# A change to a kernel

A Trainium2 kernel in Tile. Each change is traced through the code before it is run; then its result is given, and at the end why.

## The inputs

From the reference program:

~~~python
D_MODEL = 1024
BATCH = 1
SEQ = 512
DEPTH = 1
MEM_LEN = 256
N_BRANCH = 3
MIX_W = D_MODEL // 2
CONV_K = 3
SB_HEADS = 8
SB_HEAD_DIM = MIX_W // SB_HEADS
SB_BLOCK = 128
RET_HEADS = 4
RET_HEAD_DIM = MIX_W // RET_HEADS
RET_CHUNK = 128
XA_HEADS = 4
XA_HEAD_DIM = D_MODEL // XA_HEADS
D_FF = 4 * D_MODEL
ROPE_BASE = 10000.0
EPS = 1e-6
SPLIT_POINTS = tuple(MIX_W * i for i in range(1, 11))
IN_COLS = 10 * MIX_W + N_BRANCH * D_MODEL
kernel_name = "hybrid_gated_conv_stickbreak_retention_block"
_drawn_inputs = setup_inputs
def setup_inputs(seed: int = 0) -> dict:
    key = jax.random.key(seed)
    ks = jax.random.split(key, 20)
    f32 = jnp.float32
    def nrm(k, shape, scale):
        return jax.random.normal(k, shape, f32) * scale
    return {
        "x": nrm(ks[0], (BATCH, SEQ, D_MODEL), 1.0),
        "mem": nrm(ks[1], (BATCH, MEM_LEN, D_MODEL), 1.0),
        "norm_mix_g": 1.0 + nrm(ks[2], (DEPTH, D_MODEL), 0.02),
        "w_in": nrm(ks[3], (DEPTH, D_MODEL, IN_COLS), D_MODEL ** -0.5),
        "b_gate": nrm(ks[4], (DEPTH, N_BRANCH, D_MODEL), 0.02),
        "conv_w": nrm(ks[5], (DEPTH, CONV_K, MIX_W), CONV_K ** -0.5),
        "conv_b": nrm(ks[6], (DEPTH, MIX_W), 0.02),
        "ret_norm_g": 1.0 + nrm(ks[7], (DEPTH, MIX_W), 0.02),
        "w_branch": nrm(ks[8], (DEPTH, N_BRANCH, MIX_W, D_MODEL), MIX_W ** -0.5),
        "w_o": nrm(ks[9], (DEPTH, D_MODEL, D_MODEL), D_MODEL ** -0.5),
        "norm_xa_g": 1.0 + nrm(ks[10], (DEPTH, D_MODEL), 0.02),
        "norm_mem_g": 1.0 + nrm(ks[11], (DEPTH, D_MODEL), 0.02),
        "w_xq": nrm(ks[12], (DEPTH, D_MODEL, D_MODEL), D_MODEL ** -0.5),
        "w_xkv": nrm(ks[13], (DEPTH, D_MODEL, 2 * D_MODEL), D_MODEL ** -0.5),
        "w_xo": nrm(ks[14], (DEPTH, D_MODEL, D_MODEL), D_MODEL ** -0.5),
        "norm_mlp_g": 1.0 + nrm(ks[15], (DEPTH, D_MODEL), 0.02),
        "w_up": nrm(ks[16], (DEPTH, D_MODEL, D_FF), D_MODEL ** -0.5),
        "w_down": nrm(ks[17], (DEPTH, D_FF, D_MODEL), D_FF ** -0.5),
        "final_g": 1.0 + nrm(ks[18], (D_MODEL,), 0.02),
    }
def setup_inputs(seed=0):
    import zlib
    import numpy as np
    out = dict(_drawn_inputs(seed))
    spreads = {}
    factors = {'b_gate': 8.0,
     'conv_b': 5.815,
     'ret_norm_g': 8.0,
     'norm_xa_g': 8.0,
     'norm_mem_g': 8.0,
     'norm_mlp_g': 9.959,
     'final_g': 8.51}
    for name, (base, spread) in spreads.items():
        noise = np.random.default_rng([zlib.crc32(name.encode()), seed]).standard_normal(out[name].shape)
        drawn = base * np.exp(spread * noise) if base else spread * noise
        out[name] = __import__('jax').numpy.asarray(drawn.astype(out[name].dtype))
    for name, factor in factors.items():
        out[name] = (out[name] * factor).astype(out[name].dtype)
    return out
~~~

## The kernel

This version passes the check below.

~~~python
from contextlib import ExitStack
import numpy as np
import concourse.bass as bass
import concourse.tile as tile
from concourse import mybir
from concourse.masks import make_identity
from concourse._compat import with_exitstack
F32 = mybir.dt.float32
F32R = mybir.dt.float32r
AF = mybir.ActivationFunctionType
ALU = mybir.AluOpType
P = 128
T = 512
D = 1024
KT = D // P
NT = T // P
MEM = 256
W = 512
SBH, SBD = 8, 64
RH, RD = 4, 128
XH, XD = 4, 256
FF = 4096
EPS = 1e-6
CW = 1024
C_BG, C_CW, C_CB, C_RG = 0, 24, 36, 40
C_N = 44
UNITS, SCRS = 31, 12
RAWS, WBUFS, AHEAD = 3, 5, 1
@with_exitstack
def trunk_kernel(ctx: ExitStack, tc: tile.TileContext, x, mem, par, rot, dqd, kdec, g_mix, g_xa, g_mem, g_mlp,
                 g_fin, w_in, w_br, w_o, w_xq, w_xk, w_xv, w_xo, w_up, w_down, out):
    nc = tc.nc
    te, act, dve, pool = nc.tensor, nc.scalar, nc.vector, nc.gpsimd
    const = ctx.enter_context(tc.tile_pool(name="const", bufs=1))
    wpool = ctx.enter_context(tc.tile_pool(name="wpool", bufs=1))
    upool = ctx.enter_context(tc.tile_pool(name="upool", bufs=1))
    spool = ctx.enter_context(tc.tile_pool(name="spool", bufs=1))
    small = ctx.enter_context(tc.tile_pool(name="small", bufs=4))
    psum = ctx.enter_context(tc.tile_pool(name="psum", bufs=4, space=bass.MemoryType.PSUM))
    def unit(name, shape=(P, 2, 512), dt=F32R):
        return upool.tile(list(shape), dt, name=name, tag="u", bufs=UNITS)
    def scr(name, shape=(P, 512), dt=F32):
        return spool.tile(list(shape), dt, name=name, tag="s", bufs=SCRS)
    def mmps(name="mm"):
        return psum.tile([P, 512], F32, name=name, tag="mm", bufs=4)
    def atps(name="at"):
        return psum.tile([P, 512], F32, name=name, tag="at", bufs=4)
    class Split:
        def __init__(self, name, n, cols=512):
            self.per = 1024 // cols
            self.n, self.cols = n, cols
            self.h = [unit(name + "_h", (P, self.per, cols)) for _ in range(n // self.per)]
            self.l = [unit(name + "_l", (P, self.per, cols)) for _ in range(n // self.per)]
        def __call__(self, k):
            return self.h[k // self.per][:, k % self.per, :], self.l[k // self.per][:, k % self.per, :]
        def span(self, k, n, sl):
            assert k % self.per + n <= self.per
            u, o = k // self.per, k % self.per
            return self.h[u][:, o:o + n, sl], self.l[u][:, o:o + n, sl]
    ident = const.tile([P, P], F32, name="ident")
    make_identity(nc, ident)
    half = const.tile([P, 4], F32, name="half")
    pool.memset(half, -0.5)
    ones = const.tile([P, 512], F32, name="ones")
    pool.memset(ones, 1.0)
    prm = const.tile([P, C_N], F32, name="prm")
    kdt = const.tile([P, RH], F32, name="kdt")
    def load_g(g, eng=None):
        g_bc = unit("g_bc", (P, D), F32)
        (eng or act).dma_start(out=g_bc, in_=g.rearrange("(o d) -> o d", o=1).broadcast_to([P, D]))
        return g_bc
    def load_x():
        xs = [unit("x", (P, D), F32) for _ in range(NT)]
        for t in range(NT):
            act.dma_start(out=xs[t], in_=x[t * P:(t + 1) * P, :])
        return xs
    class Stream:
        def __init__(self, keys):
            self.keys = keys
            self.raw, self.parts = {}, {}
            self.nd = self.ns = 0
        def load(self, n):
            while self.nd < min(n, len(self.keys)):
                raw = wpool.tile([P, CW], F32, name="w_raw", bufs=RAWS)
                t, c = self.keys[self.nd]
                nc.sync.dma_start(out=raw, in_=t[c])
                self.raw[self.nd] = raw
                self.nd += 1
        def pump(self, i, ahead):
            while self.ns < min(len(self.keys), i + ahead):
                self.load(self.ns + RAWS)
                raw = self.raw.pop(self.ns)
                wh = wpool.tile([P, CW], F32R, name="w_hi", bufs=WBUFS)
                wl = wpool.tile([P, CW], F32R, name="w_lo", bufs=WBUFS)
                act.copy(out=wh, in_=raw)
                dve.tensor_tensor(out=wl, in0=raw, in1=wh.bitcast(F32), op=ALU.subtract)
                self.parts[self.ns] = (wh, wl)
                self.ns += 1
    plan = []
    def item(fn, *chunks):
        plan.append((chunks, fn))
    def capture(build):
        n = len(plan)
        build()
        got = plan[n:]
        del plan[n:]
        return got
    def run_plan():
        keys, index = [], {}
        for chunks, _ in plan:
            for t, c in chunks:
                k = (t.tensor.name, c)
                if k not in index:
                    index[k] = len(keys)
                    keys.append((t, c))
        st = S["stream"] = Stream(keys)
        done = 0
        for chunks, fn in plan:
            if chunks:
                ids = [index[(t.tensor.name, c)] for t, c in chunks]
                new = max(done, max(ids) + 1)
                st.pump(new, AHEAD)
                done = new
                fn(*[st.parts[i] for i in ids])
            else:
                fn()
        plan.clear()
    def split(hi, lo, src):
        act.copy(out=hi, in_=src)
        dve.tensor_tensor(out=lo, in0=src, in1=hi.bitcast(F32), op=ALU.subtract)
    def split_scaled(hi, lo, src, s):
        act.activation(out=hi, in_=src, func=AF.Copy, scale=s)
        dve.scalar_tensor_tensor(out=lo, in0=src, scalar=s, in1=hi.bitcast(F32),
                                 op0=ALU.mult, op1=ALU.subtract)
    def mm3(ps, lh, ll, rh, rl, first, last):
        te.matmul(ps, lh, rh, start=first, stop=False)
        te.matmul(ps, lh, rl, start=False, stop=False)
        te.matmul(ps, ll, rh, start=False, stop=last)
    def wv(w, a):
        return [t.rearrange("p (a b) -> p a b", a=a) for t in w]
    def proj_t(ps, w, a, sl=slice(None), nk=8, c0=0):
        wh, wl = wv(w, nk)
        for k in range(nk):
            ah, al = a(k)
            mm3(ps, wh[:, k, c0:c0 + P], wl[:, k, c0:c0 + P], ah[:, sl], al[:, sl], k == 0, k == nk - 1)
    def proj_m(ps, ws, a, t, k0, nk):
        for i, w in enumerate(ws):
            wh, wl = wv(w, 2)
            for j in range(2):
                k = k0 + 2 * i + j
                ah, al = a(k)
                sl = slice(t * P, (t + 1) * P)
                mm3(ps, ah[:, sl], al[:, sl], wh[:, j, :], wl[:, j, :], k == 0, k == nk - 1)
    def items_m(src, c0, a, done, nt=NT, tok_outer=False):
        chunks = [(src, c0 + i) for i in range(4)]
        if tok_outer:
            pss = {}
            for t in range(nt):
                def mm(*ws, t=t):
                    pss[t] = mmps()
                    proj_m(pss[t], ws, a(), t, 0, 8)
                item(mm, *chunks)
                item(lambda t=t: done(t, pss[t]))
        else:
            pss = []
            for i in range(4):
                def fn(w, i=i):
                    if i == 0:
                        pss.extend(mmps() for _ in range(nt))
                    for t in range(nt):
                        proj_m(pss[t], [w], a(), t, 2 * i, 8)
                        if i == 3:
                            done(t, pss[t])
                item(fn, chunks[i])
    def rstd_of(ms, n):
        r = small.tile([P, n], F32, name="rstd")
        pool.tensor_tensor(out=r, in0=ms, in1=half[:, :n], op=ALU.pow)
        return r
    def sumsq(src, c, ss, dst):
        cs = slice(c * 512, (c + 1) * 512)
        act.activation(out=dst[:, cs], in_=src[:, cs], func=AF.Square, accum_out=ss[:, c:c + 1])
    def norm_rstd(ss):
        ms = small.tile([P, 1], F32, name="ms")
        dve.scalar_tensor_tensor(out=ms, in0=ss[:, 1:2], scalar=1.0 / D, in1=ss[:, 0:1],
                                 op0=ALU.mult, op1=ALU.add)
        return rstd_of(ms, 1)
    def norm_begin(key, src):
        S["xn", key] = unit("xn", (P, D), F32)
        S["ss", key] = small.tile([P, 2], F32, name="ss", bufs=6)
        ss = S["ss", key]
        sumsq(src, 0, ss, S["xn", key])
        dve.tensor_scalar(out=ss[:, 0:1], in0=ss[:, 0:1], scalar1=1.0 / D, scalar2=EPS,
                          op0=ALU.mult, op1=ALU.add)
    def norm_end(key, src, g_bc):
        xn, ss = S["xn", key], S.pop(("ss", key))
        sumsq(src, 1, ss, xn)
        r = norm_rstd(ss)
        dve.scalar_tensor_tensor(out=xn, in0=src, scalar=r, in1=g_bc, op0=ALU.mult, op1=ALU.mult)
    def norm_T(key, dst, t):
        xn = S.pop(("xn", key))
        for g in range(2):
            ps = atps()
            for k in range(4):
                c = g * 4 + k
                te.transpose(ps[:, k * P:(k + 1) * P], xn[:, c * P:(c + 1) * P], ident)
            pv = ps.rearrange("p (a b) -> p a b", a=4)
            for o in range(0, 4, dst.per):
                hi, lo = dst.span(g * 4 + o, dst.per, slice(t * P, (t + 1) * P))
                split(hi, lo, pv[:, o:o + dst.per, :])
    S = {}
    def first_loads():
        xs = S["xs"] = [unit("x", (P, D), F32) for _ in range(NT)]
        ld = lambda t: nc.sync.dma_start(out=xs[t], in_=x[t * P:(t + 1) * P, :])
        st = S["stream"]
        ld(0)
        S["g"] = load_g(g_mix, nc.sync)
        act.preload_act_table_set("natural_log_exp_and_others")
        st.load(2)
        ld(1)
        st.load(3)
        ld(2)
        ld(3)
        act.dma_start(out=prm, in_=par)
        act.dma_start(out=kdt, in_=kdec)
        S["hT"] = Split("hT", KT)
    def norm_x0(t):
        norm_begin(t, S["xs"][t])
        norm_end(t, S["xs"][t], S["g"])
    hT = lambda: S["hT"]
    item(first_loads)
    item(lambda: norm_x0(0))
    item(lambda: norm_T(0, S["hT"], 0))
    def item_t(fn, src, c, a=hT, sl=slice(None)):
        def go(w):
            ps = mmps()
            proj_t(ps[:, sl], w, a(), sl)
            fn(ps)
        item(go, (src, c))
    sec = lambda i: 4 * i
    def sv_alloc():
        S["v"] = [unit("sb_v", (P, 2, 4, 2 * SBD)) for _ in range(4)]
    def sv_done(t, ps):
        for i in range(2):
            dst = S["v"][2 * i + t // 2][:, t % 2]
            split(dst[:, :, 0:SBD], dst[:, :, SBD:2 * SBD],
                  ps[:, i * 256:(i + 1) * 256].rearrange("p (a d) -> p a d", a=4))
    item(sv_alloc)
    sv = capture(lambda: items_m(w_in, sec(5), hT, sv_done, tok_outer=True))
    for t in range(NT):
        plan.append(sv[2 * t])
        if t < NT - 1:
            item(lambda t=t: norm_x0(t + 1))
        plan.append(sv[2 * t + 1])
        if t < NT - 1:
            item(lambda t=t: norm_T(t + 1, S["hT"], t + 1))
    def sq_done(m):
        def fn(ps):
            q = S["sq", m] = unit("sb_q")
            split_scaled(q[:, 0, :], q[:, 1, :], ps, SBD ** -0.5)
        return fn
    def sk_done(m):
        def fn(ps):
            k = S["sk", m] = unit("sb_k")
            split(k[:, 0, :], k[:, 1, :], ps)
        return fn
    def diag(ap):
        pool.affine_select(out=ap, in_=ap, pattern=[[-1, P]], base=0, channel_multiplier=1,
                           compare_op=ALU.is_gt, fill=0.0)
    def sb_scores(hd, tb):
        hp, e = divmod(hd, 2)
        q, k = S["sq", hp], S["sk", hp]
        rows = slice(64 * e, 64 * e + 64)
        s = (tb + 1) * P
        tsl = slice(tb * P, s)
        z = atps("z")
        mm3(z[:, :s], q[rows, 0, tsl], q[rows, 1, tsl], k[rows, 0, :s], k[rows, 1, :s], True, True)
        e1 = scr("sb_e")
        act.activation(out=e1[:, :s], in_=z[:, :s], func=AF.Abs)
        act.activation(out=e1[:, :s], in_=e1[:, :s], func=AF.Exp, scale=-1.0)
        act.activation(out=e1[:, :s], in_=e1[:, :s], func=AF.Ln, bias=1.0)
        dve.scalar_tensor_tensor(out=e1[:, :s], in0=z[:, :s], scalar=0.0, in1=e1[:, :s],
                                 op0=ALU.max, op1=ALU.add)
        diag(e1[:, tsl])
        suf = scr("sb_suf")
        dve.tensor_tensor_scan(out=suf[:, :s][:, ::-1], data0=ones[:, :s], data1=e1[:, :s][:, ::-1],
                               initial=0.0, op0=ALU.mult, op1=ALU.add)
        dve.tensor_tensor(out=suf[:, :s], in0=z[:, :s], in1=suf[:, :s], op=ALU.subtract)
        act.activation(out=suf[:, :s], in_=suf[:, :s], func=AF.Exp)
        diag(suf[:, tsl])
        S["a", hd, tb] = suf
    def sb_transpose(hd, tb):
        a = S.pop(("a", hd, tb))
        n = tb + 1
        aps = atps("aT")
        for sb in range(n):
            te.transpose(aps[:, sb * P:(sb + 1) * P], a[:, sb * P:(sb + 1) * P], ident)
        src = aps[:, :n * P].rearrange("p (a b) -> p a b", b=P)
        if tb == 0:
            S["aT", hd, 0] = unit("sb_a0", (P, 2, 4, P))
        if tb == 2:
            S["aT", hd, 1] = [unit("sb_a1", (P, 8, P)) for _ in range(2)]
        if tb < 2:
            u = S["aT", hd, 0]
            hi, lo = u[:, 0], u[:, 1]
            o = tb
        else:
            hi, lo = S["aT", hd, 1]
            o = 3 * (tb - 2)
        split(hi[:, o:o + n, :], lo[:, o:o + n, :], src)
    def sb_out(hd, tp):
        if tp == 0:
            S["o", hd] = atps("o")
        o = S["o", hd]
        hl = S.pop(("aT", hd, tp))
        hl = [hl[:, 0], hl[:, 1]] if tp == 0 else hl
        ostart = [0, 1] if tp == 0 else [0, 3]
        nblk = 1 if tp == 0 else 3
        for sb in range(nblk + 1):
            vv = S["v"][2 * (hd // 4) + sb // 2][:, sb % 2, hd % 4, :]
            for i in range(2):
                if sb < nblk:
                    step = ostart[1] - ostart[0]
                    rhs = hl[i][:, sb:sb + step + 1:step, :]
                    dst = o[:, 2 * tp * P:(2 * tp + 2) * P]
                else:
                    rhs = hl[i][:, ostart[1] + sb, :]
                    dst = o[:, (2 * tp + 1) * P:(2 * tp + 2) * P]
                te.matmul(dst, vv, rhs, start=sb == 0 and i == 0, stop=sb == nblk and i == 1,
                          skip_group_check=True)
        if tp == 1:
            hp, e = divmod(hd, 2)
            rows = slice(64 * e, 64 * e + 64)
            if e == 0:
                S["op", hp] = scr("sb_o")
            op = S["op", hp]
            act.copy(out=op[rows, :], in_=o[64:128, :])
            dve.tensor_tensor(out=op[rows, :], in0=o[0:64, :], in1=op[rows, :], op=ALU.add)
            if e == 1:
                u = S["sb", hp] = unit("sb_out")
                split(u[:, 0, :], u[:, 1, :], op)
                del S["op", hp]
            del S["o", hd]
    def branch(name):
        return lambda: (lambda k: (S[name, k][:, 0, :], S[name, k][:, 1, :]))
    def cc_done(m):
        def fn(ps):
            S["cc"] = scr("cv_c")
            act.copy(out=S["cc"], in_=ps)
        return fn
    def ch_done(m):
        def fn(ps):
            u = S["cu"] = scr("cv_u", (P, 514))
            pool.memset(u[:, 0:2], 0.0)
            dve.tensor_tensor(out=u[:, 2:514], in0=ps, in1=S["cc"], op=ALU.mult)
        return fn
    def cb_done(m):
        def fn(ps):
            u, cv = S["cu"], S["cc"]
            w_ = lambda i: prm[:, C_CW + i * 4 + m:C_CW + i * 4 + m + 1]
            dve.tensor_scalar(out=cv, in0=u[:, 0:512], scalar1=w_(0),
                              scalar2=prm[:, C_CB + m:C_CB + m + 1], op0=ALU.mult, op1=ALU.add)
            for i in (1, 2):
                dve.scalar_tensor_tensor(out=cv, in0=u[:, i:i + 512], scalar=w_(i), in1=cv,
                                         op0=ALU.mult, op1=ALU.add)
            dve.tensor_tensor(out=cv, in0=ps, in1=cv, op=ALU.mult)
            o = S["cv", m] = unit("cv_out")
            split(o[:, 0, :], o[:, 1, :], cv)
        return fn
    def ret_tables():
        S["rot"] = unit("rot", (P, 2, 512), F32)
        S["dqd"] = unit("dqd", (P, 2, RH, P), F32)
        act.dma_start(out=S["rot"], in_=rot)
        act.dma_start(out=S["dqd"], in_=dqd)
        S["rv"] = [unit("r_v", (P, 2, 512), F32) for _ in range(2)]
    def rv_done(t, ps):
        act.copy(out=S["rv"][t // 2][:, t % 2, :], in_=ps)
    def rot_done(h, i):
        def fn(ps):
            if i == 0:
                S["rqk", h] = unit("r_qk", (P, 2, 512), F32)
            dst = S["rqk", h][:, i, :]
            sw = scr("r_sw")
            act.copy(out=sw[0:64, :], in_=ps[64:128, :])
            act.copy(out=sw[64:128, :], in_=ps[0:64, :])
            pool.tensor_tensor(out=sw, in0=sw, in1=S["rot"][:, 1, :], op=ALU.mult)
            dve.tensor_tensor(out=dst, in0=ps, in1=S["rot"][:, 0, :], op=ALU.mult)
            dve.tensor_tensor(out=dst, in0=dst, in1=sw, op=ALU.add)
        return fn
    def t_item(fn, s, m):
        item_t(fn, w_in, sec(s) + m)
    t_item(sq_done(0), 3, 0)
    t_item(sk_done(0), 4, 0)
    def sqk(m):
        t_item(sq_done(m), 3, m)
        t_item(sk_done(m), 4, m)
    def conv(m):
        t_item(cc_done(m), 1, m)
        t_item(ch_done(m), 2, m)
        t_item(cb_done(m), 0, m)
    def rqk(h):
        t_item(rot_done(h, 0), 6, h)
        t_item(rot_done(h, 1), 7, h)
    def fillers():
        sqk(1), conv(0), conv(1), conv(2), sqk(2), conv(3)
        item(ret_tables)
        rqk(0), sqk(3), rqk(1), rqk(2), rqk(3)
        items_m(w_in, sec(8), hT, rv_done, tok_outer=True)
    steps = [(hd, tb) for hd in range(SBH) for tb in range(NT)]
    fill = capture(fillers)
    def dec(i, h):
        return S["dqd"][:, i, h:h + 1, :].broadcast_to([P, NT, P])
    v4 = lambda ap: ap.rearrange("p (n i) -> p n i", n=NT)
    gam = [float(1.0 - 2.0 ** (-5.0 - h)) for h in range(RH)]
    def rg_done(h):
        def fn(ps):
            sg = S["sg", h] = scr("r_sg")
            act.activation(out=sg, in_=ps, func=AF.Sigmoid)
            dve.tensor_tensor(out=sg, in0=ps, in1=sg, op=ALU.mult)
        return fn
    def ret_a(h):
        qk = S["rqk", h]
        hs = slice(h * P, (h + 1) * P)
        sc = atps("sc")
        kt_ = atps("kt")
        for n in range(NT):
            sl = slice(n * P, (n + 1) * P)
            te.matmul(sc[:, sl], qk[:, 1, sl], qk[:, 0, sl], start=True, stop=True)
            if n < NT - 1:
                te.transpose(kt_[:, sl], qk[:, 1, sl], ident)
        scT = S["scT", h] = scr("r_sc")
        dve.tensor_tensor(out=v4(scT), in0=v4(sc), in1=dec(0, h), op=ALU.mult)
        kd = scr("r_kd")
        act.activation(out=kd[:, :3 * P], in_=kt_[:, :3 * P], func=AF.Copy, scale=kdt[:, h:h + 1])
        qd = S["qd", h] = scr("r_qd")
        pool.tensor_tensor(out=v4(qd), in0=v4(qk[:, 0, :]), in1=dec(1, h), op=ALU.mult)
        kv = atps("kv")
        for n in range(NT - 1):
            sl = slice(n * P, (n + 1) * P)
            te.matmul(kv[:, sl], kd[:, sl], S["rv"][n // 2][:, n % 2, hs], start=True, stop=True)
        st = S["st", h] = scr("r_st")
        act.copy(out=st[:, 0:P], in_=kv[:, 0:P])
        for n in range(1, NT - 1):
            sl = slice(n * P, (n + 1) * P)
            dve.scalar_tensor_tensor(out=st[:, sl], in0=st[:, (n - 1) * P:n * P], scalar=gam[h] ** P,
                                     in1=kv[:, sl], op0=ALU.mult, op1=ALU.add)
    def ret_b(h):
        hs = slice(h * P, (h + 1) * P)
        o = atps("ro")
        scT, qd, st = S.pop(("scT", h)), S.pop(("qd", h)), S.pop(("st", h))
        for n in range(NT):
            sl = slice(n * P, (n + 1) * P)
            te.matmul(o[:, sl], scT[:, sl], S["rv"][n // 2][:, n % 2, hs], start=True, stop=n == 0)
            if n > 0:
                te.matmul(o[:, sl], qd[:, sl], st[:, (n - 1) * P:n * P], start=False, stop=True)
        mv = small.tile([P, NT, 2], F32, name="r_mv")
        for n in range(NT):
            bs = small.tile([P, 6], F32, name="r_bs")
            dve.bn_stats(out=bs, in_=o[:, n * P:(n + 1) * P])
            dve.bn_aggr(out=mv[:, n, :], in_=bs)
        ve = small.tile([P, NT], F32, name="r_ve")
        dve.tensor_scalar(out=ve, in0=mv[:, :, 1], scalar1=EPS, scalar2=None, op0=ALU.add)
        rs = rstd_of(ve, NT)
        on = S["on", h] = scr("r_on")
        for n in range(NT):
            sl = slice(n * P, (n + 1) * P)
            dve.tensor_scalar(out=on[:, sl], in0=o[:, sl], scalar1=mv[:, n, 0:1],
                              scalar2=rs[:, n:n + 1], op0=ALU.subtract, op1=ALU.mult)
    def ret_c(h):
        on, sg = S.pop(("on", h)), S.pop(("sg", h))
        oT = atps("roT")
        for n in range(NT):
            sl = slice(n * P, (n + 1) * P)
            te.transpose(oT[:, sl], on[:, sl], ident)
        dve.scalar_tensor_tensor(out=sg, in0=oT, scalar=prm[:, C_RG + h:C_RG + h + 1], in1=sg,
                                 op0=ALU.mult, op1=ALU.mult)
        u = S["rt", h] = unit("rt_out")
        split(u[:, 0, :], u[:, 1, :], sg)
    def gates(n, name):
        for d in range(KT):
            def fn(wg, wb, d=d):
                ps = mmps()
                proj_t(ps, wg, hT())
                gt = scr("gt")
                bcol = C_BG + n * KT + d
                act.activation(out=gt, in_=ps, func=AF.Sigmoid, bias=prm[:, bcol:bcol + 1])
                ps2 = mmps()
                proj_t(ps2, wb, branch(name)(), nk=4, c0=(d % 2) * P)
                if n == 0 and d % 2 == 0:
                    S["mg", d // 2] = unit("mg", (P, 2, 512), F32)
                m = S["mg", d // 2][:, d % 2, :]
                if n == 0:
                    dve.tensor_tensor(out=m, in0=ps2, in1=gt, op=ALU.mult)
                else:
                    dve.tensor_tensor(out=gt, in0=ps2, in1=gt, op=ALU.mult)
                    dve.tensor_tensor(out=m, in0=m, in1=gt, op=ALU.add)
                if n == 2:
                    if d == 0:
                        S["mgs"] = Split("mgs", KT)
                    hi, lo = S["mgs"](d)
                    split(hi, lo, m)
            item(fn, (w_in, 40 + n * KT + d), (w_br, n * 4 + d // 2))
    def second():
        for h in range(RH):
            t_item(rg_done(h), 9, h)
        gates(0, "cv")
    g = capture(second)
    nfill = 0
    nafter = 0
    for i in range(len(steps) + 2):
        if i < len(steps):
            item(lambda st=steps[i]: sb_scores(*st))
        else:
            plan.append(g[nafter])
            nafter += 1
        want = min(len(fill), (i + 1) * len(fill) // len(steps) + 1)
        while nfill < want:
            plan.append(fill[nfill])
            nfill += 1
        if 1 <= i <= len(steps):
            item(lambda st=steps[i - 1]: sb_transpose(*st))
        if 2 <= i:
            hd, tb = steps[i - 2]
            if tb % 2 == 1:
                item(lambda hd=hd, tb=tb: sb_out(hd, tb // 2))
    chain = [(ret_a, 0), (ret_a, 1), (ret_b, 0), (ret_b, 1), (ret_c, 0), (ret_a, 2), (ret_c, 1),
             (ret_a, 3), (ret_b, 2), (ret_b, 3), (ret_c, 2), (ret_c, 3)]
    for it, (f, h) in zip(g[nafter:] + [None] * nafter, chain):
        if it:
            plan.append(it)
        item(lambda f=f, h=h: f(h))
    def mem_norm():
        g_bc = load_g(g_mem)
        S["mT"] = Split("mT", KT, MEM)
        for t in range(2):
            m_sb = unit("m_sb", (P, D), F32)
            act.dma_start(out=m_sb, in_=mem[t * P:(t + 1) * P, :])
            norm_begin(t, m_sb)
            norm_end(t, m_sb, g_bc)
            norm_T(t, S["mT"], t)
    gates(1, "sb")
    item(mem_norm)
    gates(2, "rt")
    def add_x(c):
        def done(t, ps):
            dst = S["x"][t][:, c * 512:(c + 1) * 512]
            dve.tensor_tensor(out=dst, in0=ps, in1=dst, op=ALU.add)
        return done
    def reload_x():
        S["x"] = load_x()
    def proj_norm(src, a, g, after):
        items_m(src, 0, a, add_x(0))
        def begin():
            S["g"] = load_g(g)
            S["hT"] = Split("hT", KT)
            for t in range(NT):
                norm_begin(t, S["x"][t])
        item(begin)
        its = capture(lambda: items_m(src, 4, a, add_x(1), tok_outer=True))
        for t in range(NT):
            plan.extend(its[2 * t:2 * t + 2])
            item(lambda t=t: norm_end(t, S["x"][t], S["g"]))
            if t > 0:
                item(lambda t=t: norm_T(t - 1, S["hT"], t - 1))
        after(lambda: item(lambda: norm_T(NT - 1, S["hT"], NT - 1)))
    item(reload_x)
    def xk_alloc():
        S["kT"] = Split("xk", KT, MEM)
        S["xv"] = Split("xv", 2, D)
    item(xk_alloc)
    def xk_done(d):
        def fn(ps):
            hi, lo = S["kT"](d)
            split(hi, lo, ps[:, :MEM])
        return fn
    def xv_done(c):
        def fn(t, ps):
            hi, lo = S["xv"](t)
            cs = slice(c * 512, (c + 1) * 512)
            split(hi[:, cs], lo[:, cs], ps)
        return fn
    def kv_proj(last_T):
        for d in range(KT):
            item_t(xk_done(d), w_xk, d, a=lambda: S["mT"], sl=slice(0, MEM))
            if d == 3:
                last_T()
        items_m(w_xv, 0, lambda: S["mT"], xv_done(0), nt=2)
    proj_norm(w_o, lambda: S["mgs"], g_xa, kv_proj)
    def xq_done(d):
        def fn(ps):
            if d == 0:
                S["xq"] = Split("xq", KT)
            hi, lo = S["xq"](d)
            split_scaled(hi, lo, ps, XD ** -0.5)
        return fn
    def xa_scores(h, tp):
        sc = atps("xsc")
        for i in range(2):
            sl = slice((2 * tp + i) * P, (2 * tp + i + 1) * P)
            for k in range(2):
                d = 2 * h + k
                qh, ql = S["xq"](d)
                mm3(sc[:, i * MEM:(i + 1) * MEM], qh[:, sl], ql[:, sl], *S["kT"](d), k == 0, k == 1)
        nmx = small.tile([P, 2], F32, name="x_mx")
        dve.tensor_reduce(out=nmx, in_=sc.rearrange("p (a b) -> p a b", a=2),
                          axis=mybir.AxisListType.X, op=ALU.max)
        dve.tensor_scalar(out=nmx, in0=nmx, scalar1=-1.0, scalar2=None, op0=ALU.mult)
        p = S["xp", h, tp] = scr("x_p")
        sm = small.tile([P, 2], F32, name="x_sm")
        for i in range(2):
            act.activation(out=p[:, i * MEM:(i + 1) * MEM], in_=sc[:, i * MEM:(i + 1) * MEM],
                           func=AF.Exp, bias=nmx[:, i:i + 1], accum_out=sm[:, i:i + 1])
        dve.reciprocal(out=sm, in_=sm)
        for i in range(2):
            dve.tensor_scalar(out=p[:, i * MEM:(i + 1) * MEM], in0=p[:, i * MEM:(i + 1) * MEM],
                              scalar1=sm[:, i:i + 1], scalar2=None, op0=ALU.mult)
    def xa_transpose(h, tp):
        p = S.pop(("xp", h, tp))
        pp = atps("xpp")
        for i in range(2):
            for k in range(2):
                te.transpose(pp[:, (k * 2 + i) * P:(k * 2 + i + 1) * P],
                             p[:, i * MEM + k * P:i * MEM + (k + 1) * P], ident)
        if tp == 0:
            S["pT", h] = [unit("xpT") for _ in range(2)]
        hi, lo = S["pT", h]
        sl = slice(tp * 2 * P, (tp + 1) * 2 * P)
        split(hi[:, :, sl], lo[:, :, sl], pp.rearrange("p (a b) -> p a b", a=2))
    def xa_out(h):
        if h == 0:
            S["xo"] = Split("xo", KT)
        ph, pl = S.pop(("pT", h))
        for d in (2 * h, 2 * h + 1):
            ps = mmps()
            cs = slice(d * P, (d + 1) * P)
            for m in range(2):
                vh, vl = S["xv"](m)
                mm3(ps, vh[:, cs], vl[:, cs], ph[:, m, :], pl[:, m, :], m == 0, m == 1)
            hi, lo = S["xo"](d)
            split(hi, lo, ps)
    xv1 = capture(lambda: items_m(w_xv, 4, lambda: S["mT"], xv_done(1), nt=2))
    for i in range(KT + 4):
        if i < KT:
            item_t(xq_done(i), w_xq, i)
        else:
            plan.append(xv1[i - KT])
        h, tp = divmod(i - 2, 2)
        if 0 <= h < XH:
            item(lambda h=h, tp=tp: xa_scores(h, tp))
        h, tp = divmod(i - 3, 2)
        if 0 <= h < XH:
            item(lambda h=h, tp=tp: xa_transpose(h, tp))
            if tp == 1 and h < 2:
                item(lambda h=h: xa_out(h))
    item(lambda: xa_out(2))
    item(lambda: xa_out(3))
    def up_done(d):
        def fn(ps):
            if d == 0:
                S["u"] = Split("u", KT)
            r = scr("relu")
            act.activation(out=r, in_=ps, func=AF.Relu)
            dve.tensor_tensor(out=r, in0=r, in1=r, op=ALU.mult)
            hi, lo = S["u"](d)
            split(hi, lo, r)
        return fn
    def first_up(last_T):
        n, pss = 4, {}
        for half_ in range(2):
            for d in range(n):
                def go(w, d=d, half_=half_):
                    if half_ == 0:
                        pss[d] = mmps()
                    sl = slice(256 * half_, 256 * half_ + 256)
                    proj_t(pss[d][:, sl], w, hT(), sl)
                    if half_ == 1:
                        up_done(d)(pss[d])
                item(go, (w_up, d))
                if half_ == 0 and d == 1:
                    last_T()
        for d in range(n, KT):
            item_t(up_done(d), w_up, d)
    proj_norm(w_xo, lambda: S["xo"], g_mlp, first_up)
    for r in range(4):
        if r > 0:
            for d in range(KT):
                item_t(up_done(d), w_up, KT * r + d)
        items_m(w_down, 8 * r, lambda: S["u"], add_x(0))
        if r < 3:
            items_m(w_down, 8 * r + 4, lambda: S["u"], add_x(1))
    def final_begin():
        S["g"] = load_g(g_fin)
        for t in range(NT):
            norm_begin(t, S["x"][t])
    def final(t):
        y, ss = S["xn", t], S["ss", t]
        sumsq(S["x"][t], 1, ss, y)
        r = norm_rstd(ss)
        for c, eng in ((0, nc.sync), (1, act)):
            cs = slice(c * 512, (c + 1) * 512)
            dve.scalar_tensor_tensor(out=y[:, cs], in0=S["x"][t][:, cs], scalar=r, in1=S["g"][:, cs],
                                     op0=ALU.mult, op1=ALU.mult)
            eng.dma_start(out=out[t * P:(t + 1) * P, cs], in_=y[:, cs])
    item(final_begin)
    its = capture(lambda: items_m(w_down, 28, lambda: S["u"], add_x(1), tok_outer=True))
    for t in range(NT):
        plan.extend(its[2 * t:2 * t + 2])
        item(lambda t=t: final(t))
    run_plan()
def _tables():
    f = np.float32
    pos = np.arange(T, dtype=f)
    inv = (f(10000.0) ** (-np.arange(0, RD, 2, dtype=f) / f(RD))).astype(f)
    ang = (pos[:, None] * inv[None, :]).astype(f).astype(np.float64)
    cos, sin = np.cos(ang).T, np.sin(ang).T
    lg = np.log1p(-np.exp2(-5.0 - np.arange(RH)))
    i = np.arange(P, dtype=np.float64)
    scale = RD ** -0.5
    rel = i[None, :] - i[:, None]
    rot, dqd, kd = np.zeros((P, 2, T)), np.zeros((P, 2, RH, P)), np.zeros((P, RH))
    rot[:, 0] = np.concatenate([cos, cos], 0)
    rot[:, 1] = np.concatenate([-sin, sin], 0)
    for h in range(RH):
        dqd[:, 0, h] = np.where(rel >= 0, np.exp(np.maximum(rel, 0) * lg[h]), 0) * scale
        dqd[:, 1, h] = np.exp((i + 1) * lg[h])[None, :]
        kd[:, h] = np.exp((P - 1 - i) * lg[h]) * scale
    return rot.astype(f), dqd.astype(f), kd.astype(f)
def _pack_t(w):
    n = w.shape[1]
    return w.reshape(KT, P, n // P, P).transpose(2, 1, 0, 3).reshape(n // P, P, CW)
def _pack_m(w):
    k, n = w.shape
    return w.reshape(k // 256, 2, P, n // 512, 512).transpose(3, 0, 2, 1, 4).reshape(-1, P, CW)
def _pack_b(w):
    n = w.shape[1]
    return w.reshape(4, P, n // 256, 256).transpose(2, 1, 0, 3).reshape(n // 256, P, CW)
def _lay_out(i):
    a = {k: np.asarray(v) for k, v in i.items()}
    w_in = a["w_in"][0]
    secs = [(_pack_m if s in (5, 8) else _pack_t)(w_in[:, s * W:(s + 1) * W]) for s in range(10)]
    col = lambda v: v.reshape(-1, P).T
    par = np.concatenate([col(a["b_gate"][0]), col(a["conv_w"][0]), col(a["conv_b"][0]),
                          col(a["ret_norm_g"][0])], axis=1)
    rot, dqd, kdec = _tables()
    xkv = a["w_xkv"][0]
    return {
        "x": a["x"][0],
        "mem": a["mem"][0],
        "par": par,
        "rot": rot,
        "dqd": dqd,
        "kdec": kdec,
        "g_mix": a["norm_mix_g"][0], "g_xa": a["norm_xa_g"][0], "g_mem": a["norm_mem_g"][0],
        "g_mlp": a["norm_mlp_g"][0], "g_fin": a["final_g"],
        "w_in": np.concatenate(secs + [_pack_t(w_in[:, 10 * W:])], axis=0),
        "w_br": np.concatenate([_pack_b(a["w_branch"][0, n]) for n in range(3)], axis=0),
        "w_o": _pack_m(a["w_o"][0]),
        "w_xq": _pack_t(a["w_xq"][0]),
        "w_xk": _pack_t(xkv[:, :D]),
        "w_xv": _pack_m(xkv[:, D:]),
        "w_xo": _pack_m(a["w_xo"][0]),
        "w_up": _pack_t(a["w_up"][0]),
        "w_down": np.concatenate([_pack_m(a["w_down"][0, r * D:(r + 1) * D]) for r in range(4)], axis=0),
    }
_INS = ["x", "mem", "par", "rot", "dqd", "kdec", "g_mix", "g_xa", "g_mem", "g_mlp", "g_fin", "w_in", "w_br", "w_o",
        "w_xq", "w_xk", "w_xv", "w_xo", "w_up", "w_down"]
_OUTS = [((T, D), "float32")]
def kernel(**inputs):
    import concourse.bacc as _bacc
    from concourse.bass_utils import run_bass_kernel_spmd as _run
    laid = _lay_out(inputs)
    nc = _bacc.Bacc("TRN2", target_bir_lowering=False, num_devices=1)
    arrays, args = {}, []
    for name in _INS:
        a = np.ascontiguousarray(laid[name])
        arrays[f"in_{name}_dram"] = a
        args.append(nc.dram_tensor(f"in_{name}_dram", a.shape, mybir.dt.from_np(a.dtype), kind="ExternalInput").ap())
    for i, (shape, dtype) in enumerate(_OUTS):
        dt = mybir.dt.from_np(np.dtype(dtype))
        args.append(nc.dram_tensor(f"out_{i}_dram", shape, dt, kind="ExternalOutput").ap())
    with tile.TileContext(nc, schedule_with_timeline_sim=True) as tc:
        trunk_kernel(tc, *args)
    r = _run(nc, [arrays], core_ids=[0])
    return r.results[0]["out_0_dram"].reshape(1, T, D)
~~~

## The check

Each version is built for the chip and then run in the instruction-level simulator with its race detector on. The run must end, and the outputs must be finite and agree with the reference within bounds. A version can fail by a data race, a semaphore race, a deadlock, NaN or inf, wrong values, a read of memory that it has not written, or a refusal by the build. The simulator fills memory that was never written with NaN and refuses most reads of bytes that still belong to an earlier tile. Tile gives a tile its slot at its first write; tiles of one tag take their slots in the order in which the code first writes them, while other ready work may be reordered; a deadlock over slots is found when the kernel is built.

## Change 1, to the kernel above

~~~diff
--- before.py
+++ after.py
@@ -24,11 +24,12 @@
 CW = 1024
 C_BG, C_CW, C_CB, C_RG = 0, 24, 36, 40
 C_N = 44
-UNITS, SCRS = 31, 12
-RAWS, WBUFS, AHEAD = 3, 5, 1
+UNITS, SCRS = 28, 10
+RAWS, WBUFS, AHEAD = 3, 6, 2
+G7 = 1
 @with_exitstack
 def trunk_kernel(ctx: ExitStack, tc: tile.TileContext, x, mem, par, rot, dqd, kdec, g_mix, g_xa, g_mem, g_mlp,
-                 g_fin, w_in, w_br, w_o, w_xq, w_xk, w_xv, w_xo, w_up, w_down, out):
+                 g_fin, w_in, w_gate, w_br, w_o, w_xq, w_xk, w_xv, w_xo, w_up, w_down, out):
     nc = tc.nc
     te, act, dve, pool = nc.tensor, nc.scalar, nc.vector, nc.gpsimd
     const = ctx.enter_context(tc.tile_pool(name="const", bufs=1))
@@ -74,27 +75,69 @@
         for t in range(NT):
             act.dma_start(out=xs[t], in_=x[t * P:(t + 1) * P, :])
         return xs
+    def parts_of(src):
+        wh = wpool.tile([P, CW], F32R, name="w_hi", bufs=WBUFS)
+        wl = wpool.tile([P, CW], F32R, name="w_lo", bufs=WBUFS)
+        n = src.shape[1]
+        act.copy(out=wh[:, :n], in_=src)
+        dve.tensor_tensor(out=wl[:, :n], in0=src, in1=wh[:, :n].bitcast(F32), op=ALU.subtract)
+        return wh, wl
+    class Plain:
+        def __init__(self, t, c):
+            self.loads = [(t, c)]
+            self.steps = [lambda raw: parts_of(raw[0])]
+            self.parts = []
+        def get(self):
+            return self.parts[0]
+    class Seven:
+        def __init__(self, t, c):
+            self.loads = [(t, c), (t, c + 1)]
+            self.steps = [self.s0, self.s1, self.s2, self.s3]
+            self.parts = []
+        def combo(self, a0, a1, b0, b1):
+            x = wpool.tile([P, CW], F32, name="w_mix", bufs=2)
+            dve.tensor_tensor(out=x[:, :512], in0=a0, in1=a1, op=ALU.subtract)
+            dve.tensor_tensor(out=x[:, 512:], in0=b0, in1=x[:, :512] if b1 is None else b1, op=ALU.subtract)
+            return x
+        def s0(self, raw):
+            return parts_of(raw[0][:, :512])
+        def s1(self, raw):
+            ra, rb = raw
+            self.x1 = self.combo(ra[:, 512:], ra[:, :512], rb[:, :512], ra[:, 512:])
+            return parts_of(self.x1)
+        def s2(self, raw):
+            rb = raw[1]
+            return parts_of(self.combo(rb[:, :512], self.x1[:, :512], rb[:, 512:], None))
+        def s3(self, raw):
+            return parts_of(raw[1])
+        def get(self):
+            where = dict(B11=(0, 0), T1=(1, 0), T3=(1, 1), T2=(2, 0), T4=(2, 1), B22=(3, 0), B21=(3, 1))
+            return {n: [w[:, o * 512:(o + 1) * 512].rearrange("p (a b) -> p a b", a=4) for w in self.parts[i]]
+                    for n, (i, o) in where.items()}
     class Stream:
-        def __init__(self, keys):
-            self.keys = keys
-            self.raw, self.parts = {}, {}
+        def __init__(self, entries):
+            self.loads = [l for e in entries for l in e.loads]
+            self.steps, first = [], 0
+            for e in entries:
+                e.first = first
+                for i, st in enumerate(e.steps):
+                    self.steps.append((e, st, first + (len(e.loads) if i else 1)))
+                first += len(e.loads)
+                e.last = len(self.steps)
+            self.raw = {}
             self.nd = self.ns = 0
         def load(self, n):
-            while self.nd < min(n, len(self.keys)):
+            while self.nd < min(n, len(self.loads)):
                 raw = wpool.tile([P, CW], F32, name="w_raw", bufs=RAWS)
-                t, c = self.keys[self.nd]
+                t, c = self.loads[self.nd]
                 nc.sync.dma_start(out=raw, in_=t[c])
                 self.raw[self.nd] = raw
                 self.nd += 1
-        def pump(self, i, ahead):
-            while self.ns < min(len(self.keys), i + ahead):
-                self.load(self.ns + RAWS)
-                raw = self.raw.pop(self.ns)
-                wh = wpool.tile([P, CW], F32R, name="w_hi", bufs=WBUFS)
-                wl = wpool.tile([P, CW], F32R, name="w_lo", bufs=WBUFS)
-                act.copy(out=wh, in_=raw)
-                dve.tensor_tensor(out=wl, in0=raw, in1=wh.bitcast(F32), op=ALU.subtract)
-                self.parts[self.ns] = (wh, wl)
+        def pump(self, n):
+            while self.ns < min(len(self.steps), n):
+                e, fn, need = self.steps[self.ns]
+                self.load(max(need, e.first + RAWS))
+                e.parts.append(fn([self.raw[e.first + i] for i in range(len(e.loads)) if e.first + i in self.raw]))
                 self.ns += 1
     plan = []
     def item(fn, *chunks):
@@ -106,24 +149,21 @@
         del plan[n:]
         return got
     def run_plan():
-        keys, index = [], {}
+        entries, index = [], {}
         for chunks, _ in plan:
-            for t, c in chunks:
+            for kind, t, c in chunks:
                 k = (t.tensor.name, c)
                 if k not in index:
-                    index[k] = len(keys)
-                    keys.append((t, c))
-        st = S["stream"] = Stream(keys)
+                    index[k] = kind(t, c)
+                    entries.append(index[k])
+        st = S["stream"] = Stream(entries)
         done = 0
         for chunks, fn in plan:
-            if chunks:
-                ids = [index[(t.tensor.name, c)] for t, c in chunks]
-                new = max(done, max(ids) + 1)
-                st.pump(new, AHEAD)
-                done = new
-                fn(*[st.parts[i] for i in ids])
-            else:
-                fn()
+            es = [index[(t.tensor.name, c)] for _, t, c in chunks]
+            if es:
+                done = max([done] + [e.last for e in es])
+                st.pump(done + AHEAD)
+            fn(*[e.get() for e in es])
         plan.clear()
     def split(hi, lo, src):
         act.copy(out=hi, in_=src)
@@ -143,6 +183,54 @@
         for k in range(nk):
             ah, al = a(k)
             mm3(ps, wh[:, k, c0:c0 + P], wl[:, k, c0:c0 + P], ah[:, sl], al[:, sl], k == 0, k == nk - 1)
+    def mixes(a):
+        def block(k0, t0):
+            return [[half_[:, t0:t0 + 256] for half_ in a(k0 + k)] for k in range(4)]
+        def whole(k0, t0):
+            x = unit("mix", (P, 4, 256), F32)
+            for g in range(2):
+                hi, lo = a.span(k0 + 2 * g, 2, slice(t0, t0 + 256))
+                dve.tensor_tensor(out=x[:, 2 * g:2 * g + 2, :], in0=hi.bitcast(F32), in1=lo.bitcast(F32), op=ALU.add)
+            return x
+        def mix(x, y, op):
+            z = unit("mix", (P, 4, 256), F32)
+            dve.tensor_tensor(out=z, in0=x, in1=y, op=op)
+            h, l = unit("mix_h", (P, 4, 256)), unit("mix_l", (P, 4, 256))
+            split(h, l, z)
+            return z, [(h[:, k, :], l[:, k, :]) for k in range(4)]
+        out = dict(A11=block(0, 0), A12=block(4, 0), A22=block(4, 256))
+        a11, a21 = whole(0, 0), whole(0, 256)
+        _, out["S3"] = mix(a11, a21, ALU.subtract)
+        s1, out["S1"] = mix(a21, whole(4, 256), ALU.add)
+        s2, out["S2"] = mix(s1, a11, ALU.subtract)
+        _, out["S4"] = mix(whole(4, 0), s2, ALU.subtract)
+        return out
+    def seven(b, a):
+        def prod(ps, an, bn, first):
+            bh, bl = b[bn]
+            for k in range(4):
+                ah, al = a[an][k]
+                for i, (x, y) in enumerate(((bh, ah), (bh, al), (bl, ah))):
+                    te.matmul(ps[:, :256], x[:, k, :], y, start=first and k == 0 and i == 0,
+                              stop=k == 3 and i == 2, skip_group_check=True)
+        p1, p2, p3 = mmps("p1"), mmps("p2"), atps("p3")
+        s, u, y1, y2 = scr("sv_s"), scr("sv_u"), scr("sv_1"), scr("sv_2")
+        lo, hi = slice(0, 256), slice(256, 512)
+        prod(p1, "A11", "B11", True)
+        act.copy(out=s[:, lo], in_=p1[:, lo])
+        prod(p3, "S1", "T1", True)
+        act.copy(out=s[:, hi], in_=p3[:, lo])
+        prod(p1, "S2", "T2", False)
+        act.copy(out=u[:, lo], in_=p1[:, lo])
+        prod(p2, "A12", "B21", True)
+        dve.tensor_tensor(out=y1[:, lo], in0=p2[:, lo], in1=s[:, lo], op=ALU.add)
+        prod(p1, "S3", "T3", False)
+        act.copy(out=u[:, hi], in_=p1[:, lo])
+        dve.tensor_tensor(out=y2[:, hi], in0=s[:, hi], in1=u[:, hi], op=ALU.add)
+        prod(p3, "S4", "B22", False)
+        dve.tensor_tensor(out=y2[:, lo], in0=p3[:, lo], in1=u[:, lo], op=ALU.add)
+        prod(p1, "A22", "T4", False)
+        return y1, p1, y2
     def proj_m(ps, ws, a, t, k0, nk):
         for i, w in enumerate(ws):
             wh, wl = wv(w, 2)
@@ -152,7 +240,7 @@
                 sl = slice(t * P, (t + 1) * P)
                 mm3(ps, ah[:, sl], al[:, sl], wh[:, j, :], wl[:, j, :], k == 0, k == nk - 1)
     def items_m(src, c0, a, done, nt=NT, tok_outer=False):
-        chunks = [(src, c0 + i) for i in range(4)]
+        chunks = [(Plain, src, c0 + i) for i in range(4)]
         if tok_outer:
             pss = {}
             for t in range(nt):
@@ -235,7 +323,7 @@
             ps = mmps()
             proj_t(ps[:, sl], w, a(), sl)
             fn(ps)
-        item(go, (src, c))
+        item(go, (Plain, src, c))
     sec = lambda i: 4 * i
     def sv_alloc():
         S["v"] = [unit("sb_v", (P, 2, 4, 2 * SBD)) for _ in range(4)]
@@ -475,6 +563,20 @@
                                  op0=ALU.mult, op1=ALU.mult)
         u = S["rt", h] = unit("rt_out")
         split(u[:, 0, :], u[:, 1, :], sg)
+    def gated(n, d, ps2, gt):
+        if n == 0 and d % 2 == 0:
+            S["mg", d // 2] = unit("mg", (P, 2, 512), F32)
+        m = S["mg", d // 2][:, d % 2, :]
+        if n == 0:
+            dve.tensor_tensor(out=m, in0=ps2, in1=gt, op=ALU.mult)
+        else:
+            dve.tensor_tensor(out=gt, in0=ps2, in1=gt, op=ALU.mult)
+            dve.tensor_tensor(out=m, in0=m, in1=gt, op=ALU.add)
+        if n == 2:
+            if d % 2 == 0:
+                S["mgs", d // 2] = [unit("mgs") for _ in range(2)]
+            hi, lo = S["mgs", d // 2]
+            split(hi[:, d % 2, :], lo[:, d % 2, :], m)
     def gates(n, name):
         for d in range(KT):
             def fn(wg, wb, d=d):
@@ -485,20 +587,24 @@
                 act.activation(out=gt, in_=ps, func=AF.Sigmoid, bias=prm[:, bcol:bcol + 1])
                 ps2 = mmps()
                 proj_t(ps2, wb, branch(name)(), nk=4, c0=(d % 2) * P)
-                if n == 0 and d % 2 == 0:
-                    S["mg", d // 2] = unit("mg", (P, 2, 512), F32)
-                m = S["mg", d // 2][:, d % 2, :]
-                if n == 0:
-                    dve.tensor_tensor(out=m, in0=ps2, in1=gt, op=ALU.mult)
-                else:
-                    dve.tensor_tensor(out=gt, in0=ps2, in1=gt, op=ALU.mult)
-                    dve.tensor_tensor(out=m, in0=m, in1=gt, op=ALU.add)
-                if n == 2:
-                    if d == 0:
-                        S["mgs"] = Split("mgs", KT)
-                    hi, lo = S["mgs"](d)
-                    split(hi, lo, m)
-            item(fn, (w_in, 40 + n * KT + d), (w_br, n * 4 + d // 2))
+                gated(n, d, ps2, gt)
+            item(fn, (Plain, w_in, 40 + n * KT + d), (Plain, w_br, n * 4 + d // 2))
+    def gates7(n, name):
+        for q in range(KT // 2):
+            def fn(wg, wb, q=q):
+                y1, p1, y2 = seven(wg, S["mix"])
+                for e, y in enumerate((y1, y2)):
+                    d = 2 * q + e
+                    b = prm[:, C_BG + n * KT + d:C_BG + n * KT + d + 1]
+                    if e == 0:
+                        act.activation(out=y[:, 256:], in_=p1[:, :256], func=AF.Sigmoid, bias=b)
+                        act.activation(out=y[:, :256], in_=y[:, :256], func=AF.Sigmoid, bias=b)
+                    else:
+                        act.activation(out=y, in_=y, func=AF.Sigmoid, bias=b)
+                    ps2 = atps()
+                    proj_t(ps2, wb, branch(name)(), nk=4, c0=e * P)
+                    gated(n, d, ps2, y)
+            item(fn, (Seven, w_gate, (n - G7) * KT + 2 * q), (Plain, w_br, n * 4 + q))
     def second():
         for h in range(RH):
             t_item(rg_done(h), 9, h)
@@ -537,9 +643,11 @@
             norm_begin(t, m_sb)
             norm_end(t, m_sb, g_bc)
             norm_T(t, S["mT"], t)
-    gates(1, "sb")
-    item(mem_norm)
-    gates(2, "rt")
+    def make_mix():
+        S["mix"] = mixes(S["hT"])
+    item(make_mix)
+    for n, name in ((1, "sb"), (2, "rt")):
+        (gates7 if n >= G7 else gates)(n, name)
     def add_x(c):
         def done(t, ps):
             dst = S["x"][t][:, c * 512:(c + 1) * 512]
@@ -584,7 +692,9 @@
             if d == 3:
                 last_T()
         items_m(w_xv, 0, lambda: S["mT"], xv_done(0), nt=2)
-    proj_norm(w_o, lambda: S["mgs"], g_xa, kv_proj)
+    item(mem_norm)
+    mgs = lambda k: [t[:, k % 2, :] for t in S["mgs", k // 2]]
+    proj_norm(w_o, lambda: mgs, g_xa, kv_proj)
     def xq_done(d):
         def fn(ps):
             if d == 0:
@@ -674,7 +784,7 @@
                     proj_t(pss[d][:, sl], w, hT(), sl)
                     if half_ == 1:
                         up_done(d)(pss[d])
-                item(go, (w_up, d))
+                item(go, (Plain, w_up, d))
                 if half_ == 0 and d == 1:
                     last_T()
         for d in range(n, KT):
@@ -727,6 +837,11 @@
 def _pack_t(w):
     n = w.shape[1]
     return w.reshape(KT, P, n // P, P).transpose(2, 1, 0, 3).reshape(n // P, P, CW)
+def _pack_s(w):
+    n = w.shape[1]
+    b = w.reshape(2, 4, P, n // 256, 2, P).transpose(3, 0, 4, 2, 1, 5).reshape(n // 256, 2, 2, P, 512)
+    c = np.stack([b[:, 0, 0], b[:, 0, 1], b[:, 1, 1], b[:, 1, 0]], axis=1)
+    return c.reshape(n // 256, 2, 2, P, 512).transpose(0, 1, 3, 2, 4).reshape(-1, P, CW)
 def _pack_m(w):
     k, n = w.shape
     return w.reshape(k // 256, 2, P, n // 512, 512).transpose(3, 0, 2, 1, 4).reshape(-1, P, CW)
@@ -751,7 +866,8 @@
         "kdec": kdec,
         "g_mix": a["norm_mix_g"][0], "g_xa": a["norm_xa_g"][0], "g_mem": a["norm_mem_g"][0],
         "g_mlp": a["norm_mlp_g"][0], "g_fin": a["final_g"],
-        "w_in": np.concatenate(secs + [_pack_t(w_in[:, 10 * W:])], axis=0),
+        "w_in": np.concatenate(secs + [_pack_t(w_in[:, 10 * W:10 * W + G7 * D])], axis=0),
+        "w_gate": _pack_s(w_in[:, 10 * W + G7 * D:]),
         "w_br": np.concatenate([_pack_b(a["w_branch"][0, n]) for n in range(3)], axis=0),
         "w_o": _pack_m(a["w_o"][0]),
         "w_xq": _pack_t(a["w_xq"][0]),
@@ -761,7 +877,7 @@
         "w_up": _pack_t(a["w_up"][0]),
         "w_down": np.concatenate([_pack_m(a["w_down"][0, r * D:(r + 1) * D]) for r in range(4)], axis=0),
     }
-_INS = ["x", "mem", "par", "rot", "dqd", "kdec", "g_mix", "g_xa", "g_mem", "g_mlp", "g_fin", "w_in", "w_br", "w_o",
+_INS = ["x", "mem", "par", "rot", "dqd", "kdec", "g_mix", "g_xa", "g_mem", "g_mlp", "g_fin", "w_in", "w_gate", "w_br", "w_o",
         "w_xq", "w_xk", "w_xv", "w_xo", "w_up", "w_down"]
 _OUTS = [((T, D), "float32")]
 def kernel(**inputs):
~~~

### Trace

**1. Hunks in order.**
- Constants: `UNITS` 31→28, `SCRS` 12→10, `WBUFS` 5→6, `AHEAD` 1→2, `G7 = 1`. A new DRAM input `w_gate`.
- `parts_of`, `Plain`, `Seven`, `Stream`: weights become entries with steps. There is a new tag `w_mix` with 2 bufs.
- `run_plan`: keys become entries, and the pump counts steps.
- `mixes`, `seven`: new tiles on tag `u` (`mix`, `mix_h`, `mix_l`), four `s` tiles, banks p1/p2 (tag `mm`) and p3 (tag `at`).
- `items_m`, `item_t`, `first_up`: chunks gain `Plain`.
- `gated`, `gates`, `gates7`: gate combination. `mgs` is now allocated in pairs.
- `make_mix` goes before branches 1 and 2. `mem_norm` moves after them.
- `_pack_s`, `_lay_out`, `_INS`: host layout.

**2. Packing.** `_pack_s` turns axes (k-half, k, p, q, e, col) into (q, k-half, e, p, k·col). It stacks B11, B12, B22, B21, two per chunk. Width 2048 gives 8 groups, so 16 chunks. Branch 1 uses bases 0, 2, 4, 6 and branch 2 uses 8 to 14. Each entry also reads base+1, so the largest is 15. In bounds.

**3. Algebra.** Is the seven-product scheme correct?
- `s1` makes T1=B12−B11 and T3=B22−B12. `s2` makes T2=B22−T1 and "T4"=B21−T2.
- p1 holds A11·B11, then +S2·T2, +S3·T3, +A22·(B21−T2), which is C21.
- y1 low is P1+P2 = C11. y2 low is (S1·T1+S4·B22)+(P1+S2·T2) = C12. y2 high is S1·T1+U3 = C22.

The identities hold. Only the first matmul on each of p1, p2, p3 has `start`. By the Trainium skill's PSUM page, later matmuls without it add where the bits are set, and a synchronised read of a partial sum is allowed. Each sum starts its own bank with 256 columns, so nothing clears another group's bits.

**4. Raw stream.** For an entry with first load f, `self.load(max(need, e.first + RAWS))` brings in f, f+1, f+2. The slot for f+2 belonged to f−1, whose steps were all emitted earlier. `Seven.s0` sees both raws. `w_mix`: the third tile reuses x1, whose readers `s1` and `s2` are already emitted. No cycle here.

**5. Weight slots.** A seven item uses 5 steps and pumps 2 ahead, which is 7 tiles per tag against 6 slots. Does this lock? The seventh can take B11's slot, and B11's last reader is `prod(p1, "A11", "B11", True)`. That reader needs hT and p1, not the seventh tile, so it can be scheduled while the copy waits. A `tok_outer` group holds 4+2=6, and `first_up` also 4+2=6. This tag alone does not lock.

**6. Tag `s` at 10.** After `ret_a(1)` the live tiles are four `r_sg` plus scT, qd, st for two heads, which makes 10. The `st` of head 1 can take the place of kd, since the `kv` matmuls come first. The next `gt` is an eleventh. The `ro` matmuls of `ret_b(0)` need neither `gt` nor any tile behind it on tag `at`, so they can run first and free three slots. Afterwards no more than 10 are live, `ret_a(3)` included. `seven` takes 4 per item. No cycle follows.

**7. SBUF total.** Units 28·4096=114688. Scratch 10·2080=20800. Weights (3+12+2)·4096=69632. Constants are about 2816 and small tiles about 1088. The sum is about 209024 bytes, against about 208 KiB. It fits, and is slightly below the previous sum of about 209088.

**8. Tag `u` on entry to `make_mix`.** The tiles still to be read are:
- hT: `Split("hT", KT)` with 2 per unit, 4 high + 4 low = 8. A11, A12 and A22 are slices of it.
- `mg`: 4, read by `gated` for n=1 and 2.
- `sb_out` results `S["sb", 0..3]`: 4, read by branch 1.
- `rt_out` results: 4, read by branch 2.

That is 20. The cv tiles, rot, dqd, rv, rqk and sb_v are past their last readers. `mem_norm` comes later and adds none. Eight slots remain.

**9. `mixes` by hand, releasing each tile as early as possible.**
- `a11`, `a21`: 22.
- S3: z is 23. h and l make 25, and z is released: 24.
- `whole(4, 256)`: 25. z = s1: 26. The sum frees a21 and that whole: 24. S1 h,l: 26 (a11, S3×2, s1, S1×2).
- S2: z = s2: 27. Its subtract frees s1 and a11: 25. S2 h,l: 27 (S3×2, S1×2, S2×2, s2).
- `mix(whole(4, 0), s2, ALU.subtract)`: the whole is number 28. Then `z = unit("mix", (P, 4, 256), F32)` is number 29.

The write `dve.tensor_tensor(out=z, in0=x, in1=y, op=op)` reads both x (the whole) and s2. Neither can be released before it. There are 28 slots.

**10. Can any of the other 26 be released first, by reordering as in steps 5 and 6?**
- S1, S2, S3 and hT are read by every `seven` through the last q of branch 2.
- `sb` tiles are read by `proj_t` of every q of branch 1, the last at q=3. Its w_br chunk is many steps later on `w_hi`, which has 6 slots. The slot of B22 for q=0 is held until `prod(p3, "S4", "B22", False)`, and that needs S4, hence z. With B22 and p3 held in this way by the q before it, and only 4 slots on tag `at`, q=3 likely cannot get its weights.
- `rt` tiles are read later still, and `mg` tiles are last read at n=2, behind the same weights.

Every holder waits on z, and z waits on a holder. Unlike steps 5 and 6, no independent reader can go first.

**11. Remaining places.** The `mgs` pairs for n=2 would peak at the last q, after `seven` has freed its operands; this is not reached. Operands of the new instructions are legal: p1, p2 and p3 are read one PSUM input at a time, and the matmuls pair F32R with F32R. `S["mgs", …]` is written before `mgs` reads it.

**12. Weighing.** Algebra, packing, stream and bytes hold. The slot count on tag `u` does not: the z of S4 needs a 29th live unit with 28 slots, independent of schedule. The forecast is a deadlock over slots, found while the kernel is built.

Verdict before the run: it deadlocks (chance of passing: 6 in 100).

### Result

The version deadlocked.

~~~text
DeadlockException: Deadlock detected!
Tile mix_3138 (needed by I-3139, InstTensorTensor from kernel.py::197) is waiting for a slot of tag 'u' of pool 'upool' (bufs=28); all of that tag's slots are held by hT_h_103, hT_h_104, hT_h_105, hT_h_106, hT_l_107, hT_l_108, hT_l_109, hT_l_110, mg_2553, mg_2714, mg_2847, mg_2980, mix_3129, mix_3135, mix_h_3116, mix_h_3125, mix_h_3131, mix_l_3117, mix_l_3126, mix_l_3132, rt_out_2722, rt_out_2855, rt_out_3096, rt_out_3105, sb_out_1064, sb_out_1556, sb_out_2069, sb_out_2384.
Tile p3_3504 (needed by I-3522, InstMatmult from kernel.py::214) is waiting for a slot of tag 'at' of pool 'psum' (bufs=4); all of that tag's slots are held by at_3292, at_3455, p3_3178, p3_3341.
Tile w_raw_3646 (needed by I-3647, InstDMACopy from kernel.py::133) is waiting for a slot of tag 'w_raw' (without tag= or offset=, a tile's tag is its name) of pool 'wpool' (bufs=3); all of that tag's slots are held by w_raw_3483, w_raw_3489, w_raw_3644.
Tile w_hi_3636 (needed by I-3638, InstTensorCopy from kernel.py::82) is waiting for a slot of tag 'w_hi' (without tag= or offset=, a tile's tag is its name) of pool 'wpool' (bufs=6); all of that tag's slots are held by w_hi_3151, w_hi_3314, w_hi_3335, w_hi_3477, w_hi_3485, w_hi_3498.
If the tiles on a line above must be live at the same time, raise bufs= for their tag or give some of them another tag.
  line 896, in kernel: with tile.TileContext(nc, schedule_with_timeline_sim=True) as tc:
~~~

## Trying a fix

Steps 8 to 10 found this fault. `mix_3138` is step 9's 29th unit, the S4 sum, against `bufs=28`. Holders `mix_3129` and `mix_3135` are s2 and `whole(4, 0)`, with six split tiles and 20 entry tiles. Freeing just `mix_3138` fails: eight splits fill 28 already, so the fp32 sums leave tag `u`.

~~~diff
--- before.py
+++ after.py
@@ -188,14 +188,16 @@
             return [[half_[:, t0:t0 + 256] for half_ in a(k0 + k)] for k in range(4)]
         def whole(k0, t0):
-            x = unit("mix", (P, 4, 256), F32)
+            x = [scr("mix", (P, 2, 256)) for _ in range(2)]
             for g in range(2):
                 hi, lo = a.span(k0 + 2 * g, 2, slice(t0, t0 + 256))
-                dve.tensor_tensor(out=x[:, 2 * g:2 * g + 2, :], in0=hi.bitcast(F32), in1=lo.bitcast(F32), op=ALU.add)
+                dve.tensor_tensor(out=x[g], in0=hi.bitcast(F32), in1=lo.bitcast(F32), op=ALU.add)
             return x
         def mix(x, y, op):
-            z = unit("mix", (P, 4, 256), F32)
-            dve.tensor_tensor(out=z, in0=x, in1=y, op=op)
+            z = [scr("mix", (P, 2, 256)) for _ in range(2)]
             h, l = unit("mix_h", (P, 4, 256)), unit("mix_l", (P, 4, 256))
-            split(h, l, z)
+            for g in range(2):
+                ks = slice(2 * g, 2 * g + 2)
+                dve.tensor_tensor(out=z[g], in0=x[g], in1=y[g], op=op)
+                split(h[:, ks, :], l[:, ks, :], z[g])
             return z, [(h[:, k, :], l[:, k, :]) for k in range(4)]
         out = dict(A11=block(0, 0), A12=block(4, 0), A22=block(4, 256))
~~~

Tag `u` now holds 20 entry tiles plus eight splits, exactly 28. Tag `s` needs at most about 8 of 10 slots for the sums, after the `ret_*` tiles drain; each half has 512 columns, so no byte total grows. The waits on `at`, `w_raw` and `w_hi` should drain once S4 exists. The risk is a later fault this one hid: 28 units in `proj_norm` and the cross-attention items need readers to run ahead, and `seven` is unrun numerically. Chance of passing: 77 in 100.

The patched version passed the check.

The run confirms that with the fp32 sums on tag `s` the build completes and the values agree; the patched version was not run on a chip. The patch cures the fault for the check: eight `mix_h`/`mix_l` units and 20 others fit in 28. The seven-product branches, `UNITS` and `SCRS` stay. In `mix` it replaces three whole-width instructions by six half-width ones, while `whole` already wrote its sum in two halves, and the sums now share the ten scratch slots. The sentence "Freeing just `mix_3138` fails" holds only if that sum stays on tag `u`, where z, the eight splits and the 20 others make 29. By the same count, moving only the S4 sum to another tag would have fitted: 28 while it is written, then 28 again once s2 and `whole(4, 0)` have given way to the last two splits.

## Why change 1 failed

The rule that decides the case is that an instruction's output needs its slot while that instruction's inputs still hold theirs. It follows from the slot behaviour stated with the check, and the message's holder list bears it out. Before the change tag `u` had 31 slots and no `mixes` tiles, so the 20 units with later readers left ample room.

On a chip. The build stops while the instructions are being ordered, so no program exists and nothing reaches a chip.

The trace in hindsight. Steps 8 to 10 decided it: 20 units on entry, eight more held at S4, and an output with no slot.

Step 11 is false in "would peak at the last q". At q=2 of branch 2 the live units are 8 hT + 8 mixes + 4 `rt_out` + 2 `mg` + 6 `mgs` = 28, exactly full. At q=3, before `seven` frees its operands, they are 27.

The byte sum recounts to 209024, and the patch adds nothing to it. The patched version keeps the weight slots of step 5, the ten scratch slots of step 6 and the full q=2, so those doubts are settled for Tile's build.

To carry over. When a change adds tiles to a shared tag or lowers its bufs, list the tiles that still have later readers, then add each temporary in write order, counting an output together with the inputs its own instruction reads.
